# Starting the shared expert's first gate/up product and the router split inside the output-projection block, with new PSUM banks for that product and a new opening order for the experts block

A Trainium2 kernel in raw Bass, reviewed for correctness before it was run.

## The reference

~~~python
import math
import jax, jax.numpy as jnp
from jax import lax
import numpy as np
D_MODEL = 1024
BATCH = 1
SEQ = 512
DEPTH = 1
CHUNK = 64
PLE_DIM = 256
SG_BLOCK = 128
SG_GROUPS = 4
SG_WIDTH = 512
SG_GROUP_CH = SG_WIDTH // SG_GROUPS
SB_HEADS = 8
SB_HEAD_DIM = 64
SB_WIDTH = SB_HEADS * SB_HEAD_DIM
SB_QBLOCK = 128
IN_SIZES = (SG_WIDTH, SG_WIDTH, SB_WIDTH, SB_WIDTH, SB_WIDTH, D_MODEL, D_MODEL)
IN_PROJ_WIDTH = 2 * SG_WIDTH + 3 * SB_WIDTH + 2 * D_MODEL
IN_SPLITS = (SG_WIDTH, 2 * SG_WIDTH, 2 * SG_WIDTH + SB_WIDTH, 2 * SG_WIDTH + 2 * SB_WIDTH,
             2 * SG_WIDTH + 3 * SB_WIDTH, 2 * SG_WIDTH + 3 * SB_WIDTH + D_MODEL)
N_EXPERTS = 64
N_GROUPS = 8
TOPK_GROUPS = 4
TOP_K = 8
EXPERT_FF = 256
SHARED_FF = 256
ROUTED_SCALE = 2.5
MOE_BLOCK = 128
LN_EPS = 1e-5
DEEPNORM_ALPHA = (2.0 * DEPTH) ** 0.25
DEEPNORM_BETA = (8.0 * DEPTH) ** -0.25
kernel_name = "hybrid_sgmlp_stickbreak_moe_deepnorm"
def layer_norm(x, g, b):
    xf = x.astype(jnp.float32)
    mu = jnp.mean(xf, axis=-1, keepdims=True)
    xc = xf - mu
    var = jnp.mean(jnp.square(xc), axis=-1, keepdims=True)
    y = xc * lax.rsqrt(var + LN_EPS)
    return (y * g.astype(jnp.float32) + b.astype(jnp.float32)).astype(x.dtype)
def spatial_gating(u, v, ln_g, ln_b, w_s, b_s):
    bsz, seq, _ = u.shape
    nb = seq // SG_BLOCK
    v = layer_norm(v, ln_g, ln_b).reshape(bsz, nb, SG_BLOCK, SG_GROUPS, SG_GROUP_CH)
    pos = jnp.arange(SG_BLOCK)
    mask = (pos[None, :] // CHUNK) <= (pos[:, None] // CHUNK)
    w = jnp.where(mask[None], w_s, jnp.zeros_like(w_s))
    s = jnp.einsum('gij,bnjgc->bnigc', w, v) + b_s.T[None, None, :, :, None]
    return u * s.reshape(bsz, seq, SG_WIDTH)
def stick_breaking_attention(q, k, v):
    bsz, seq, _, _ = q.shape
    q = q.transpose(0, 2, 1, 3)
    k = k.transpose(0, 2, 1, 3)
    v = v.transpose(0, 2, 1, 3)
    scale = 1.0 / math.sqrt(SB_HEAD_DIM)
    outs = []
    for blk in range(seq // SB_QBLOCK):
        lo = blk * SB_QBLOCK
        hi = lo + SB_QBLOCK
        z = jnp.einsum('bhqd,bhkd->bhqk', q[:, :, lo:hi], k[:, :, :hi]).astype(jnp.float32) * scale
        t_idx = lo + jnp.arange(SB_QBLOCK)[:, None]
        s_idx = jnp.arange(hi)[None, :]
        causal = s_idx < t_idx
        log_1m = jnp.where(causal, jax.nn.log_sigmoid(-z), 0.0)
        tail = lax.cumsum(log_1m, axis=3, reverse=True) - log_1m
        a = jnp.where(causal, jnp.exp(jax.nn.log_sigmoid(z) + tail), 0.0)
        outs.append(jnp.einsum('bhqk,bhkd->bhqd', a.astype(v.dtype), v[:, :, :hi]))
    o = jnp.concatenate(outs, axis=2)
    return o.transpose(0, 2, 1, 3).reshape(bsz, seq, SB_WIDTH)
def moe_ffn(x, router_w, router_bias, w_gate, w_up, w_down, sh_gate, sh_up, sh_down):
    bsz, seq, dm = x.shape
    n_tok = bsz * seq
    xf = x.reshape(n_tok, dm)
    scores = jax.nn.sigmoid((xf @ router_w).astype(jnp.float32))
    sel = scores + router_bias.astype(jnp.float32)
    grp = jnp.sum(lax.top_k(sel.reshape(n_tok, N_GROUPS, N_EXPERTS // N_GROUPS), 2)[0], axis=-1)
    _, gidx = lax.top_k(grp, TOPK_GROUPS)
    gmask = jnp.any(gidx[:, :, None] == jnp.arange(N_GROUPS)[None, None, :], axis=1)
    emask = jnp.repeat(gmask, N_EXPERTS // N_GROUPS, axis=1)
    _, eidx = lax.top_k(jnp.where(emask, sel, -jnp.inf), TOP_K)
    wsel = jnp.take_along_axis(scores, eidx, axis=1)
    wsel = wsel / jnp.sum(wsel, axis=-1, keepdims=True) * ROUTED_SCALE
    n_assign = n_tok * TOP_K
    flat_e = eidx.reshape(n_assign).astype(jnp.int32)
    flat_tok = jnp.repeat(jnp.arange(n_tok, dtype=jnp.int32), TOP_K)
    flat_w = wsel.reshape(n_assign)
    order = jnp.argsort(flat_e)
    sorted_e = flat_e[order]
    counts = jnp.bincount(flat_e, length=N_EXPERTS).astype(jnp.int32)
    starts = jnp.cumsum(counts) - counts
    padded = (counts + MOE_BLOCK - 1) // MOE_BLOCK * MOE_BLOCK
    pad_ends = jnp.cumsum(padded)
    pad_starts = pad_ends - padded
    dest = pad_starts[sorted_e] + jnp.arange(n_assign, dtype=jnp.int32) - starts[sorted_e]
    n_blocks = n_assign // MOE_BLOCK + N_EXPERTS
    n_rows = n_blocks * MOE_BLOCK
    row_tok = jnp.full((n_rows,), n_tok, jnp.int32).at[dest].set(flat_tok[order])
    row_w = jnp.zeros((n_rows,), jnp.float32).at[dest].set(flat_w[order])
    block_e = jnp.minimum(jnp.searchsorted(pad_ends, jnp.arange(n_blocks, dtype=jnp.int32) * MOE_BLOCK,
                                           side='right'), N_EXPERTS - 1)
    x_pad = jnp.concatenate([xf, jnp.zeros((1, dm), xf.dtype)], axis=0)
    def expert_block(args):
        tok, e = args
        xb = x_pad[tok]
        hb = jax.nn.silu(xb @ w_gate[e]) * (xb @ w_up[e])
        return hb @ w_down[e]
    yb = lax.map(expert_block, (row_tok.reshape(n_blocks, MOE_BLOCK), block_e))
    yb = yb.reshape(n_rows, dm) * row_w[:, None].astype(yb.dtype)
    routed = jax.ops.segment_sum(yb, row_tok, num_segments=n_tok + 1)[:n_tok]
    shared = (jax.nn.silu(xf @ sh_gate) * (xf @ sh_up)) @ sh_down
    return (routed + shared).reshape(bsz, seq, dm)
def setup_inputs(seed: int = 0) -> dict:
    key = jax.random.key(seed)
    ks = jax.random.split(key, 26)
    L = DEPTH
    D = D_MODEL
    def nrm(k, shape, scale):
        return jax.random.normal(k, shape, jnp.float32) * scale
    return {
        "x": nrm(ks[0], (BATCH, SEQ, D), 1.0),
        "p": nrm(ks[1], (DEPTH, BATCH, SEQ, PLE_DIM), 1.0),
        "ln_in_g": 1.0 + nrm(ks[2], (D,), 0.02),
        "ln_in_b": nrm(ks[3], (D,), 0.02),
        "w_in": nrm(ks[4], (L, D, IN_PROJ_WIDTH), D ** -0.5),
        "sg_ln_g": 1.0 + nrm(ks[5], (L, SG_WIDTH), 0.02),
        "sg_ln_b": nrm(ks[6], (L, SG_WIDTH), 0.02),
        "sg_w_s": nrm(ks[7], (L, SG_GROUPS, SG_BLOCK, SG_BLOCK), SG_BLOCK ** -0.5),
        "sg_b_s": 1.0 + nrm(ks[8], (L, SG_GROUPS, SG_BLOCK), 0.1),
        "w_branch_a": nrm(ks[9], (L, SG_WIDTH, D), SG_WIDTH ** -0.5),
        "w_branch_b": nrm(ks[10], (L, SB_WIDTH, D), SB_WIDTH ** -0.5),
        "w_out": nrm(ks[11], (L, D, D), D ** -0.5 * DEEPNORM_BETA),
        "ln1_g": 1.0 + nrm(ks[12], (L, D), 0.02),
        "ln1_b": nrm(ks[13], (L, D), 0.02),
        "router_w": nrm(ks[14], (L, D, N_EXPERTS), D ** -0.5),
        "router_bias": nrm(ks[15], (L, N_EXPERTS), 0.01),
        "moe_w_gate": nrm(ks[16], (L, N_EXPERTS, D, EXPERT_FF), D ** -0.5),
        "moe_w_up": nrm(ks[17], (L, N_EXPERTS, D, EXPERT_FF), D ** -0.5),
        "moe_w_down": nrm(ks[18], (L, N_EXPERTS, EXPERT_FF, D), EXPERT_FF ** -0.5 * DEEPNORM_BETA),
        "sh_w_gate": nrm(ks[19], (L, D, SHARED_FF), D ** -0.5),
        "sh_w_up": nrm(ks[20], (L, D, SHARED_FF), D ** -0.5),
        "sh_w_down": nrm(ks[21], (L, SHARED_FF, D), SHARED_FF ** -0.5 * DEEPNORM_BETA),
        "ple_w_proj": nrm(ks[22], (L, PLE_DIM, D), PLE_DIM ** -0.5 * DEEPNORM_BETA),
        "ple_w_gate": nrm(ks[23], (L, D, D), D ** -0.5),
        "ln2_g": 1.0 + nrm(ks[24], (L, D), 0.02),
        "ln2_b": nrm(ks[25], (L, D), 0.02),
    }
def reference(x, p, ln_in_g, ln_in_b, w_in, sg_ln_g, sg_ln_b, sg_w_s, sg_b_s, w_branch_a, w_branch_b,
              w_out, ln1_g, ln1_b, router_w, router_bias, moe_w_gate, moe_w_up, moe_w_down,
              sh_w_gate, sh_w_up, sh_w_down, ple_w_proj, ple_w_gate, ln2_g, ln2_b):
    bsz, seq, _ = x.shape
    h = layer_norm(x, ln_in_g, ln_in_b)
    for i in range(DEPTH):
        proj = h @ w_in[i]
        u, v_sg, q, k, v_sb, g_a, g_b = jnp.split(proj, IN_SPLITS, axis=-1)
        y_a = spatial_gating(jax.nn.gelu(u), jax.nn.gelu(v_sg), sg_ln_g[i], sg_ln_b[i], sg_w_s[i], sg_b_s[i])
        y_b = stick_breaking_attention(q.reshape(bsz, seq, SB_HEADS, SB_HEAD_DIM),
                                       k.reshape(bsz, seq, SB_HEADS, SB_HEAD_DIM),
                                       v_sb.reshape(bsz, seq, SB_HEADS, SB_HEAD_DIM))
        merged = jax.nn.sigmoid(g_a) * (y_a @ w_branch_a[i]) + jax.nn.sigmoid(g_b) * (y_b @ w_branch_b[i])
        h = layer_norm(DEEPNORM_ALPHA * h + merged @ w_out[i], ln1_g[i], ln1_b[i])
        r = DEEPNORM_ALPHA * h + moe_ffn(h, router_w[i], router_bias[i], moe_w_gate[i], moe_w_up[i],
                                         moe_w_down[i], sh_w_gate[i], sh_w_up[i], sh_w_down[i])
        r = r + jax.nn.sigmoid(r @ ple_w_gate[i]) * (p[i] @ ple_w_proj[i])
        h = layer_norm(r, ln2_g[i], ln2_b[i])
    return h
_drawn_inputs = setup_inputs
def setup_inputs(seed=0):
    import zlib
    import numpy as np
    out = dict(_drawn_inputs(seed))
    spreads = {}
    factors = {'sg_ln_g': 3.49, 'sg_ln_b': 3.434, 'ln2_g': 2.854, 'ln2_b': 2.807}
    for name, (base, spread) in spreads.items():
        noise = np.random.default_rng([zlib.crc32(name.encode()), seed]).standard_normal(out[name].shape)
        drawn = base * np.exp(spread * noise) if base else spread * noise
        out[name] = __import__('jax').numpy.asarray(drawn.astype(out[name].dtype))
    for name, factor in factors.items():
        out[name] = (out[name] * factor).astype(out[name].dtype)
    return out
~~~

## The kernel before

This version passed the check below.

Parts that the change does not touch are left out, as marked.

~~~python
from contextlib import ExitStack
import concourse.bass as bass
from concourse import mybir
P = 128
D = 1024
SEQ = 512
NT = SEQ // P
KD = D // P
SG = 512
SGG = 4
HEADS = 8
HD = 64
NE = 64
NGRP = 8
FF = 256
PLE = 256
LN_EPS = 1e-5
ALPHA = 2.0 ** 0.25
ROUTED_SCALE = 2.5
SLOTS = 96
FAR = 4096.0
HC = 2048
NSPLIT = 4
NRAW = 2
DENSE_PIECES = 26
# ... lines 26 to 30 left out
ALU = mybir.AluOpType
ACT = mybir.ActivationFunctionType
AX = mybir.AxisListType.X
KB = 1024
# ... lines 35 to 123 left out
def set_constants(nc, m, pool, base_set, constants_set):
    nc.gpsimd.memset(m.ident[:], 0.0).then_inc(base_set, 1)
    nc.gpsimd.memset(m.ident_bf[:], 0.0).then_inc(base_set, 1)
    nc.gpsimd.memset(m.future_bf[:], 0.0).then_inc(base_set, 1)
    nc.gpsimd.memset(m.earlier_bf[:], 1.0).then_inc(base_set, 1)
    nc.gpsimd.memset(m.ones_bf[:], 1.0).then_inc(base_set, 1)
    nc.gpsimd.memset(m.lower_grp[:], 1.0).then_inc(base_set, 1)
    nc.gpsimd.memset(m.eps[:], LN_EPS).then_inc(base_set, 1)
    pool.wait_ge(base_set, 7)
    for eye in (m.ident, m.ident_bf):
# ... lines 134 to 149 left out
class NormSemaphores:
    def __init__(self, nc, ctx):
        def sem(name):
            return ctx.enter_context(nc.semaphore(f"norm_{name}"))
# ... lines 154 to 160 left out
class RowNorm:
# ... lines 162 to 169 left out
    def store(self, sp, t, rows):
        sp.wait_ge(self.s.normed, self.before + t + 1)
        sp.dma_start(rows[t * P:(t + 1) * P, :], self.m.x[:, t]).then_inc(self.s.rows_out, 16)
    def stored(self, sp):
        sp.wait_ge(self.s.rows_out, 16 * (self.before + NT))
    def chained(self, dve, ins):
        self.s.links += 1
# ... lines 177 to 183 left out
    def deviate(self, act, t):
        act.wait_ge(self.s.moments, self.before + t + 1)
        deviation(self.nc, self.m, t).then_inc(self.s.rooted, 1)
    def finish(self, dve, t):
        dve.wait_ge(self.s.rooted, self.before + t + 1)
        scale_and_shift(self.nc, self.m, lambda ins: self.chained(dve, ins), t).then_inc(self.s.stats_done, 1)
    def centre(self, act, t):
        m = self.m
        act.wait_ge(self.s.stats_done, self.before + t + 1)
        self.nc.scalar.activation(m.x[:, t], m.x[:, t], ACT.Identity, bias=m.nmr[:, t],
                                  scale=m.rstd[:, t]).then_inc(self.s.scaled, 1)
    def gain(self, dve, t):
        m = self.m
        if t == 0:
            dve.wait_ge(self.s.affine_in, self.affine_count)
        dve.wait_ge(self.s.scaled, self.before + t + 1)
        self.nc.vector.tensor_tensor(m.x[:, t], m.x[:, t], m.ln_g[:], ALU.mult).then_inc(self.s.gained, 1)
    def shift(self, eng, t, unit=None):
        m = self.m
        if t == 0:
            eng.wait_ge(self.s.affine_in, self.affine_count)
        eng.wait_ge(self.s.gained, self.before + t + 1)
        (unit or self.nc.gpsimd).tensor_tensor(m.x[:, t], m.x[:, t], m.ln_b[:], ALU.add).then_inc(self.s.normed, 1)
    def view(self, t):
        b = self.banks[t % len(self.banks)]
        return self.ps[:, b:b + 2].rearrange("p b (k n) -> p (b k) n", n=P)
    def turn(self, pe, t):
        b = self.banks[t % len(self.banks)]
        pe.wait_ge(self.s.normed, self.before + t + 1)
        if t >= len(self.banks):
            pe.wait_ge(self.s.lo_done, self.before + t + 1 - len(self.banks))
        for k in range(KD):
            last = self.nc.tensor.transpose(self.ps[:, b + k // 4, (k % 4) * P:(k % 4 + 1) * P],
                                            self.m.x[:, t, k::KD], self.m.ident[:])
        last.then_inc(self.s.turned, 1)
    def high_part(self, act, t):
        act.wait_ge(self.s.turned, self.before + t + 1)
        self.nc.scalar.activation(self.m.act_hi[:, :, t * P:(t + 1) * P], self.view(t),
                                  ACT.Copy).then_inc(self.s.hi_done, 1)
    def low_part(self, dve, t):
        m = self.m
        dve.wait_ge(self.s.hi_done, self.before + t + 1)
        self.nc.vector.tensor_tensor(m.act_lo[:, :, t * P:(t + 1) * P], self.view(t),
                                     m.act_hi[:, :, t * P:(t + 1) * P].bitcast(F32),
                                     ALU.subtract).then_inc(self.s.lo_done, 1)
def dense_pieces(a):
    def columns(w, k, c, half):
# ... lines 231 to 246 left out
class WeightRing:
    def __init__(self, nc, m, ctx, tag, pieces, raw):
        self.nc, self.m, self.pieces, self.raw = nc, m, pieces, raw
        self.slots = len(raw)
        self.loaded = [ctx.enter_context(nc.semaphore(f"{tag}_loaded{i}")) for i in range(self.slots)]
        self.hi_split = ctx.enter_context(nc.semaphore(f"{tag}_hi_split"))
        self.lo_split = ctx.enter_context(nc.semaphore(f"{tag}_lo_split"))
        self.freed = {}
    def load(self, sp, i):
        if i >= self.slots:
            sp.wait_ge(self.lo_split, i - self.slots + 1)
        dst = self.raw[i % self.slots].rearrange("p (k n) -> p k n", n=512)
        src = self.pieces[i]
# ... lines 260 to 264 left out
    def loads_of(self, i):
        return 16 * sum(1 + isinstance(self.pieces[j], tuple) for j in range(i % self.slots, i + 1, self.slots))
    def split_hi(self, act, i):
        act.wait_ge(self.loaded[i % self.slots], self.loads_of(i))
        if i >= NSPLIT:
            act.wait_ge(*self.freed[i - NSPLIT])
        self.nc.scalar.activation(self.m.w_hi[:, i % NSPLIT], self.raw[i % self.slots],
                                  ACT.Copy).then_inc(self.hi_split, 1)
    def split_lo(self, eng, i, unit=None):
        eng.wait_ge(self.hi_split, i + 1)
        (unit or self.nc.vector).tensor_tensor(self.m.w_lo[:, i % NSPLIT], self.raw[i % self.slots],
                                     self.m.w_hi[:, i % NSPLIT].bitcast(F32),
                                     ALU.subtract).then_inc(self.lo_split, 1)
    def ready(self, pe, i):
        pe.wait_ge(self.lo_split, i + 1)
    def hi(self, i):
        return self.m.w_hi[:, i % NSPLIT].rearrange("p (k n) -> p k n", n=512)
# ... lines 282 to 298 left out
class FirstExperts:
    def __init__(self, nc, m, ctx, a, acc_odd_dram):
        def sem(name):
            return ctx.enter_context(nc.semaphore(f"moe_{name}"))
# ... lines 303 to 316 left out
    def clear(self, pool, q):
        self.nc.gpsimd.memset(self.m.xg[q][:], 0.0).then_inc(self.cleared, 1)
    def store_zeros(self, pool):
        pool.wait_ge(self.cleared, 1)
        for t in range(NT):
            self.nc.gpsimd.dma_start(self.acc_odd[t * P:(t + 1) * P, :], self.m.xg[0][:]).then_inc(self.put[1], 16)
class MergedTurn:
    BANKS = (3, 5)
    def __init__(self, nc, m, ps, ctx):
        self.nc, self.m, self.ps = nc, m, ps
        self.turned, self.hi_done, self.lo_done, self.rows_in = (
            ctx.enter_context(nc.semaphore(f"merged_{n}")) for n in ("turned", "hi_done", "lo_done", "rows_in"))
# ... lines 329 to 331 left out
    def turn(self, pe, t):
        if t >= 2:
            pe.wait_ge(self.lo_done, t - 1)
        b = self.BANKS[t % 2]
        for k in range(KD):
# ... lines 337 to 342 left out
    def low_part(self, dve, t):
        dve.wait_ge(self.hi_done, t + 1)
        self.nc.vector.tensor_tensor(self.m.act_lo[:, :, t * P:(t + 1) * P], self.view(t),
                                     self.m.act_hi[:, :, t * P:(t + 1) * P].bitcast(F32),
                                     ALU.subtract).then_inc(self.lo_done, 1)
def mix_block(nc, m, ps, norm_semaphores, a, h0, ring, merged_turn):
    MAIN, SIDE, Z, TURN, YB = (0, 1), 2, (3, 4), (5, 6), 7
    NA = NT * HEADS
    with ExitStack() as ctx:
        def sem(name):
            return ctx.enter_context(nc.semaphore(f"mix_{name}"))
# ... lines 354 to 365 left out
        chain, base_set, constants_set = sem("chain"), sem("base_set"), sem("constants_set")
        s_norm = norm_semaphores
        norm = RowNorm(nc, m, ps, s_norm, banks=(3, 5))
        for c in range(5):
# ... lines 370 to 374 left out
        SPLIT_AFTER_STEP = {13: (14,), 15: (15,), 16: (16,), 29: (17,), 31: (18, 19)}
        SPLIT_AFTER_GATE = {10: (20,), 11: (21,), 12: (22,)}
# ... lines 377 to 406 left out
        def _(pe):
# ... lines 408 to 443 left out
            for t in range(NT):
                pe.wait_ge(s_norm.lo_done, t + 1)
                rows_unit(t, 0, t)
            pe.wait_ge(small_in, 64)
# ... lines 448 to 574 left out
        def _(act):
# ... lines 576 to 617 left out
            def gate(g):
                act.wait_ge(gate_sum, g + 1)
                if g >= 2:
                    act.wait_ge(merged, g - 1)
                nc.scalar.activation(m.gate[:, g % 2], ps[:, MAIN[g % 2]], ACT.Sigmoid).then_inc(gate_ready, 1)
            for s in range(NA + 3):
                if s < NA:
# ... lines 625 to 656 left out
        def _(dve):
# ... lines 658 to 695 left out
            def copy_out(u, dst):
                dve.wait_ge(projected, u + 1)
                nc.vector.tensor_copy(dst, ps[:, MAIN[u % 2]]).then_inc(copied, 1)
            def gate_u(t):
                dve.wait_ge(gated, t + 1)
# ... lines 701 to 770 left out
            for g in range(8, 16):
# ... lines 772 to 774 left out
                if g == 14:
                    ring.split_lo(dve, 23)
                    merged_turn.low_part(dve, 0)
            merged_turn.low_part(dve, 1)
def out_block(nc, m, ps, norm_semaphores, a, h0, h1, ring, merged_turn, routing, early):
    MAIN = (2, 7)
    FIRST = DENSE_PIECES - 4
    with ExitStack() as ctx:
        def sem(name):
            return ctx.enter_context(nc.semaphore(f"out_{name}"))
        summed, added = sem("summed"), sem("added")
        for half in range(2):
            ring.freed[FIRST + half], ring.freed[FIRST + 2 + half] = (summed, 2 * NT - 1), (summed, 2 * NT)
        norm = RowNorm(nc, m, ps, norm_semaphores, banks=(0,))
        block = ctx.enter_context(nc.Block())
        @block.sync
        def _(sp):
            norm.load_affine(sp, a["ln1_g"][0], a["ln1_b"][0])
            routing.load_router(sp)
            early.load_gate_up(sp, Expert(0, 0, 0))
            ring.load(sp, FIRST + 4)
            sp.wait_ge(merged_turn.lo_done, NT)
            early.load_gate_up(sp, Expert(0, 0, 1))
            ring.load(sp, FIRST + 5)
            for t in range(NT):
                norm.store(sp, t, h1)
            norm.stored(sp)
        @block.tensor
        def _(pe):
            for u in range(2 * NT):
                t, c = divmod(u, 2)
                if c == 0:
                    pe.wait_ge(merged_turn.lo_done, t + 1)
                if u >= 2:
                    pe.wait_ge(added, u - 1)
                for kk in range(KD):
                    i = FIRST + 2 * c + kk // 4
                    if t == 0 and kk % 4 == 0:
                        ring.ready(pe, i)
                    last = product3(nc, ps[:, MAIN[u % 2]], m.act_hi[:, kk, t * P:(t + 1) * P],
                                    m.act_lo[:, kk, t * P:(t + 1) * P], ring.hi(i)[:, kk % 4],
                                    ring.lo(i)[:, kk % 4], kk == 0, kk == KD - 1)
                last.then_inc(summed, 1)
                if c == 1:
                    if t + 2 < NT:
                        merged_turn.turn(pe, t + 2)
                    if t >= 1:
                        norm.turn(pe, t - 1)
            norm.turn(pe, NT - 1)
        @block.scalar
        def _(act):
            ring.split_hi(act, FIRST + 2)
            ring.split_hi(act, FIRST + 3)
            for t in range(NT):
                if t + 2 < NT:
                    merged_turn.high_part(act, t + 2)
                if t >= 1:
                    norm.high_part(act, t - 1)
                norm.deviate(act, t)
                norm.centre(act, t)
            routing.split_router_high(act)
            ring.split_hi(act, FIRST + 4)
            ring.split_hi(act, FIRST + 5)
            norm.high_part(act, NT - 1)
        @block.vector
        def _(dve):
            ring.split_lo(dve, FIRST + 2)
            ring.split_lo(dve, FIRST + 3)
            dve.wait_ge(merged_turn.rows_in, 16 * NT)
            for t in range(NT):
                for c in range(2):
                    u = 2 * t + c
                    dve.wait_ge(summed, u + 1)
                    row = m.x[:, t, c * 512:(c + 1) * 512]
                    last = nc.vector.scalar_tensor_tensor(out=row, in0=row, scalar=ALPHA, in1=ps[:, MAIN[u % 2]],
                                                          op0=ALU.mult, op1=ALU.add).then_inc(added, 1)
                dve.wait_ge(added, 2 * t + 2)
                norm.statistics(dve, t)
                if t + 2 < NT:
                    merged_turn.low_part(dve, t + 2)
                norm.finish(dve, t)
                if t >= 1:
                    norm.low_part(dve, t - 1)
                norm.gain(dve, t)
            dve.wait_ge(norm_semaphores.normed, norm.before + NT - 1)
            norm.shift(dve, NT - 1, nc.vector)
            routing.split_router_low(dve)
            ring.split_lo(dve, FIRST + 4)
            ring.split_lo(dve, FIRST + 5)
            norm.low_part(dve, NT - 1)
        @block.gpsimd
        def _(pool):
            for t in range(NT - 1):
                norm.shift(pool, t)
                if t == 1:
                    early.clear(pool, 0)
                    early.store_zeros(pool)
class Routing:
    LOGIT, SCORE, MAIN, POS, ALL = 0, 3, (1, 2), 6, 7
    TURN, SUM = (4, 3), (5, 1)
    GU_PIECE = DENSE_PIECES
    def __init__(self, nc, m, ps, ctx, a, ring, acc_dram, acc_odd_dram):
        def sem(name):
            return ctx.enter_context(nc.semaphore(f"route_{name}"))
        self.nc, self.m, self.ps, self.a, self.ring = nc, m, ps, a, ring
        self.acc, self.acc_odd = acc_dram, acc_odd_dram
        self.router_in, self.down_in = sem("router_in"), sem("down_in")
        self.router_hi, self.router_split, self.logits, self.logits_out, self.logits_turned, self.scored = (
            sem("router_hi"), sem("router_split"), sem("logits"), sem("logits_out"), sem("logits_turned"), sem("scored"))
        self.picked, self.counted, self.peak_ready = sem("picked"), sem("counted"), sem("peak_ready")
        self.gu_sum, self.silu_out, self.h_ready = sem("gu_sum"), sem("silu_out"), sem("h_ready")
        self.turned, self.hT_ready, self.summed, self.acc_ready = (sem("turned"), sem("hT_ready"), sem("summed"),
                                                                   sem("acc_ready"))
        self.chain, self.index_base = sem("chain"), sem("index_base")
        self.links = 0
    def load_router(self, sp):
        m, a = self.m, self.a
        sp.dma_start(m.router[:], a["router_w"][0].rearrange("(p k) n -> p k n", p=P)).then_inc(self.router_in, 16)
        sp.dma_start(m.r_bias[:], a["router_bias"][0].partition_broadcast(P)).then_inc(self.router_in, 16)
    def load_down(self, sp):
        sp.dma_start(self.m.sh_down[:], self.a["sh_w_down"][0].rearrange("(p j) n -> p (j n)", p=P)) \
          .then_inc(self.down_in, 16)
    def set_tags(self, pool):
        nc, m = self.nc, self.m
        for t in range(NT):
            nc.gpsimd.memset(m.tags[:, t, :, 0:1], float(t * P))
            nc.gpsimd.iota(m.tags[:, t, :, 1:2], pattern=[[0, NE], [0, 1]], base=0, channel_multiplier=1,
                           allow_small_or_imprecise_dtypes=True)
            last = nc.gpsimd.memset(m.tags[:, t, :, 2:3], -FAR)
        last.then_inc(self.index_base, 1)
    def store_rows(self, pool, put):
        for t in range(NT):
            pool.wait_ge(self.acc_ready, t + 1)
            self.nc.gpsimd.dma_start(self.acc[t * P:(t + 1) * P, :], self.m.x[:, t]).then_inc(put, 16)
    def score(self, pe):
        nc, m, ps = self.nc, self.m, self.ps
        pe.wait_ge(self.router_split, 1)
        for k in range(KD):
            last = product3(nc, ps[0:NE, self.LOGIT], m.r_hi[:, k], m.r_lo[:, k], m.act_hi[:, k], m.act_lo[:, k],
                            k == 0, k == KD - 1)
        last.then_inc(self.logits, 1)
    def turn_scores(self, pe):
        nc, m, ps = self.nc, self.m, self.ps
        pe.wait_ge(self.logits_out, 1)
        for t in range(NT):
            last = nc.tensor.transpose(ps[:, self.SCORE, t * NE:(t + 1) * NE], m.logit[0:NE, t * P:(t + 1) * P],
                                       m.ident[0:NE, 0:NE])
        last.then_inc(self.logits_turned, 1)
    def gate_up(self, pe, t):
        nc, m, ps, ring = self.nc, self.m, self.ps, self.ring
        if t >= 2:
# ... lines 926 to 951 left out
    def down(self, pe, t):
# ... lines 953 to 963 left out
        last.then_inc(self.summed, 1)
    def split_router_high(self, act):
        act.wait_ge(self.router_in, 32)
        self.nc.scalar.activation(self.m.r_hi[:], self.m.router[:], ACT.Copy).then_inc(self.router_hi, 1)
    def sigmoid(self, act):
        act.wait_ge(self.logits_turned, 1)
        self.nc.scalar.activation(self.m.score[:],
                                  self.ps[:, self.SCORE, 0:NT * NE].rearrange("p (t e) -> p t e", e=NE),
                                  ACT.Sigmoid).then_inc(self.scored, 1)
    def silu(self, act, t):
        act.wait_ge(self.gu_sum, t + 1)
        self.nc.scalar.activation(self.m.sh_h[:, t], self.ps[:, self.MAIN[t % 2], 0:FF],
# ... lines 976 to 981 left out
    def chained(self, dve, ins):
        self.links += 1
        ins.then_inc(self.chain, 1)
        dve.wait_ge(self.chain, self.links)
    def split_router_low(self, dve):
        m = self.m
        dve.wait_ge(self.router_hi, 1)
        self.nc.vector.tensor_tensor(m.r_lo[:], m.router[:], m.r_hi[:].bitcast(F32),
                                     ALU.subtract).then_inc(self.router_split, 1)
    def copy_logits(self, dve):
        nc, m = self.nc, self.m
        dve.wait_ge(self.logits, 1)
        nc.vector.tensor_copy(m.logit[0:NE, :], self.ps[0:NE, self.LOGIT]).then_inc(self.logits_out, 1)
    def pick(self, dve):
        nc, m = self.nc, self.m
# ... lines 997 to 1049 left out
    def place(self, dve):
# ... lines 1051 to 1057 left out
        dve.wait_ge(self.peak_ready, 1)
    def times_up(self, dve, t):
        dve.wait_ge(self.silu_out, t + 1)
        self.nc.vector.tensor_tensor(self.m.sh_h[:, t], self.m.sh_h[:, t], self.ps[:, self.MAIN[t % 2], FF:2 * FF],
# ... lines 1062 to 1068 left out
def experts_block(nc, m, ps, a, h1, acc_dram, acc_odd_dram, CAP, early, routing, embedding):
    GU, HT, XT, Y, TAGS = (0, 1), 2, 3, 5, 7
    LEAD = 2
    LEAD4 = 4
    ROUNDS = -(-SEQ // CAP)
    QUADS = NE // 4
    STORES = NT - 1
    w_down = a["moe_w_down"][0]
    with ExitStack() as ctx:
        def sem(name):
            return ctx.enter_context(nc.semaphore(f"moe_{name}"))
# ... lines 1080 to 1141 left out
        def _(pe):
# ... lines 1143 to 1154 left out
            def turn_x(x):
# ... lines 1156 to 1160 left out
                last.then_inc(x_turned, 1)
            def gate_up(x, half):
                pe.wait_ge(gu_lo, 2 * x.it + half + 1 + 2 * LEAD)
                if half == 0:
# ... lines 1165 to 1188 left out
                        rows, cols = slice(j * CAP, (j + 1) * CAP), slice(j * D + c * 512, j * D + (c + 1) * 512)
                        last = product3(nc, ps[0:CAP, Y + c], m.hT_hi[:, x.b, rows], m.hT_lo[:, x.b, rows],
                                        m.dn_hi[:, x.b, cols], m.dn_lo[:, x.b, cols], j == 0, j == 1)
                last.then_inc(y_sum, 1)
            def body(r):
                with pe.If(r > 0):
                    for q in range(4):
                        locate(Expert(r, 0, q))
                    turn_x(Expert(r, 0, 0))
                def step(x, at=99):
                    if at == 1:
                        pe.wait_ge(routing.acc_ready, NT)
                    if at != 0:
                        turn_h(x.next(-1))
                    gate_up(x, 0)
                    if not -4 <= at <= -1:
                        locate(x.next(4))
                    gate_up(x, 1)
                    if at != -1:
                        turn_x(x.next(1))
                    if at != 0:
                        down(x.next(-1))
                all_experts(pe, r, step)
                turn_h(Expert(r, QUADS - 1, 3))
                down(Expert(r, QUADS - 1, 3))
            routing.score(pe)
            routing.turn_scores(pe)
            routing.gate_up(pe, 0)
            routing.gate_up(pe, 1)
            routing.count(pe)
            routing.gate_up(pe, 2)
            locate(Expert(0, 0, 0))
            locate(Expert(0, 0, 1))
            routing.gate_up(pe, 3)
            locate(Expert(0, 0, 2))
            locate(Expert(0, 0, 3))
            routing.turn_h(pe, 0)
            routing.turn_h(pe, 1)
            for t in range(NT):
                routing.down(pe, t)
                if t + 2 < NT:
                    routing.turn_h(pe, t + 2)
            turn_x(Expert(0, 0, 0))
            rounds(pe, body)
            embedding.tensor(pe)
        @block.scalar
        def _(act):
            def split(x, half):
                act.wait_ge(gu_in[x.b][half], 32 * x.turn2)
                act.wait_ge(gu_sum if half else half_used, x.it - 2 + 1 + LEAD)
                nc.scalar.activation(m.w_hi[:, 2 * x.b + half], m.gu_raw[:, 2 * x.b + half],
                                     ACT.Copy).then_inc(gu_hi, 1)
            def split_down(x):
                act.wait_ge(dn_in[x.b], 16 * x.turn2)
                act.wait_ge(y_sum, x.it - 2 + 1 + LEAD)
                nc.scalar.activation(m.dn_hi[:, x.b], m.dn_raw[:, x.b], ACT.Copy).then_inc(dn_hi, 1)
            def split_x(x):
                act.wait_ge(x_turned, x.it + 1 + LEAD4)
                nc.scalar.activation(m.xgT_hi[:, x.b].rearrange("p (c n) -> p c n", c=2), x_banks(),
                                     ACT.Copy).then_inc(x_hi, 1)
            def silu(x):
                act.wait_ge(gu_sum, x.it + 1 + LEAD)
                nc.scalar.activation(m.silu[0:CAP, x.b], ps[0:CAP, GU[x.b], 0:FF], ACT.Silu).then_inc(silu_out, 1)
            def split_hT(x):
                act.wait_ge(h_turned, x.it + 1)
# ... lines 1254 to 1256 left out
                act.wait_ge(put[x.b], 16 * (x.turn2 + STORES))
                nc.scalar.activation(m.y[x.b][0:CAP].rearrange("p (c n) -> p c n", n=512), ps[0:CAP, Y:Y + 2],
                                     ACT.Copy,
                                     scale=m.found[0:CAP, bass.ds(x.e, 1), 1:2].rearrange("p o c -> p (o c)")) \
                  .then_inc(y_ready, 1)
            def body(r):
                with act.If(r > 0):
                    for q in range(2):
                        split(Expert(r, 0, q), 0)
                        split(Expert(r, 0, q), 1)
                    split_x(Expert(r, 0, 0))
                def step(x, at=99):
                    if at != 0:
                        split_hT(x.next(-1))
                    if at not in (0, -1):
                        split(x.next(1), 0)
                        split(x.next(1), 1)
                    silu(x)
                    if at != -1:
                        split_x(x.next(1))
                    split_down(x)
                    if at != 0:
                        scale_y(x.next(-1))
                all_experts(act, r, step)
                split_hT(Expert(r, QUADS - 1, 3))
                scale_y(Expert(r, QUADS - 1, 3))
            act.sem_inc(y_ready, LEAD)
            split(Expert(0, 0, 0), 0)
            routing.sigmoid(act)
            split(Expert(0, 0, 0), 1)
            for t in range(NT):
                routing.silu(act, t)
            split(Expert(0, 0, 1), 0)
            routing.copy_hT(act, 0)
            routing.copy_hT(act, 1)
            split(Expert(0, 0, 1), 1)
            routing.copy_hT(act, 2)
            routing.copy_hT(act, 3)
            split_x(Expert(0, 0, 0))
            rounds(act, body)
            embedding.scalar(act)
        @block.vector
        def _(dve):
            def one_hot(x):
                dve.wait_ge(located, x.it - 1 + LEAD)
                nc.vector.tensor_tensor(m.onehot[:, x.b],
                                        m.slots[:, bass.ds(x.r * CAP, CAP)].unsqueeze(1).to_broadcast([P, NT, CAP]),
                                        m.slot_of[:, :, bass.ds(x.e, 1)].to_broadcast([P, NT, CAP]),
                                        ALU.is_equal).then_inc(hot_ready, 1)
            def find(x):
                dve.wait_ge(located, x.it + 1 + LEAD)
                nc.vector.tensor_reduce(m.found[0:CAP, bass.ds(x.e, 1), :].rearrange("p o c -> p (o c)"),
                                        ps[0:CAP, TAGS, 0:6].rearrange("p (c x) -> p c x", x=3),
                                        AX, ALU.add).then_inc(found, 1)
                dve.wait_ge(found, x.it + 1 + LEAD)
                dve.wait_ge(x_turned, x.it - 4 + 1 + LEAD4)
                nc.vector.tensor_scalar(m.get_idx[x.q][0:CAP],
                                        m.found[0:CAP, bass.ds(x.e, 1), 0:1].rearrange("p o c -> p (o c)"),
# ... lines 1315 to 1328 left out
            def split_x(x):
                dve.wait_ge(x_hi, x.it + 1)
                nc.vector.tensor_tensor(m.xgT_lo[:, x.b].rearrange("p (c n) -> p c n", c=2), x_banks(),
                                        m.xgT_hi[:, x.b].bitcast(F32).rearrange("p (c n) -> p c n", c=2),
                                        ALU.subtract).then_inc(x_lo, 1)
            def times_up(x):
                dve.wait_ge(silu_out, x.it + 1)
                nc.vector.tensor_tensor(m.h[0:CAP, x.b], m.silu[0:CAP, x.b], ps[0:CAP, GU[x.b], FF:2 * FF],
                                        ALU.mult).then_inc(h_ready, 1)
            def split_hT(x):
# ... lines 1339 to 1341 left out
            def body(r):
# ... lines 1343 to 1351 left out
                def step(x, at=99):
                    if at != 0:
                        split_hT(x.next(-1))
                    if at not in (0, -1):
                        split(x.next(1), 0)
                    if not -4 <= at <= -1:
                        find(x.next(4))
                    if at not in (0, -1):
                        split(x.next(1), 1)
                    times_up(x)
                    if at != -1:
                        split_x(x.next(1))
                    if at == 0:
                        dve.wait_ge(put[0], 16 * NT)
                    split_down(x)
                    if at != -1:
                        put_list(x)
                    if not -5 <= at <= -1:
                        one_hot(x.next(5))
                all_experts(dve, r, step)
                split_hT(Expert(r, QUADS - 1, 3))
                put_list(Expert(r, QUADS - 1, 3))
            dve.sem_inc(found, LEAD)
            dve.sem_inc(x_lo, LEAD)
            dve.sem_inc(h_ready, LEAD)
            dve.sem_inc(gu_lo, 2 * LEAD)
            dve.sem_inc(dn_lo, LEAD)
            dve.sem_inc(hT_lo, LEAD)
            dve.sem_inc(located, LEAD)
            routing.copy_logits(dve)
            routing.pick(dve)
            routing.times_up(dve, 0)
            routing.weigh(dve)
            routing.place(dve)
            routing.times_up(dve, 1)
            one_hot(Expert(0, 0, 0))
            one_hot(Expert(0, 0, 1))
            find(Expert(0, 0, 0))
            one_hot(Expert(0, 0, 2))
            find(Expert(0, 0, 1))
            one_hot(Expert(0, 0, 3))
            routing.times_up(dve, 2)
            routing.times_up(dve, 3)
            find(Expert(0, 0, 2))
            find(Expert(0, 0, 3))
            one_hot(Expert(0, 0, 4))
            dve.wait_ge(gu_lo, 2 + 2 * LEAD)
            split(Expert(0, 0, 1), 0)
            routing.add_rows(dve, 0)
            split(Expert(0, 0, 1), 1)
            for t in range(1, NT):
                routing.add_rows(dve, t)
            split_x(Expert(0, 0, 0))
            rounds(dve, body)
            embedding.vector(dve)
        @block.gpsimd
        def _(pool):
            last_token = pool.to_reg(SEQ - 1)
            def gather(x, clear=4):
# ... lines 1411 to 1413 left out
                pool.wait_ge(cleared, clear)
                nc.gpsimd.indirect_dma_start(out=m.xg[x.q][0:CAP], out_offset=None, in_=h1,
                                             in_offset=bass.IndirectOffsetOnAxis(ap=m.get_idx[x.q][0:CAP], axis=0),
                                             bounds_check=last_token, oob_is_err=False).then_inc(got[x.q], 16)
            def scatter(x):
# ... lines 1419 to 1422 left out
                pool.wait_ge(cleared, 4)
                nc.gpsimd.indirect_dma_start(out=(acc_dram, acc_odd_dram)[x.b],
                                             out_offset=bass.IndirectOffsetOnAxis(ap=m.put_idx[x.b][0:CAP], axis=0),
                                             in_=m.y[x.b][0:CAP], in_offset=None, bounds_check=last_token,
                                             oob_is_err=False, compute_op=ALU.add).then_inc(put[x.b], 16)
            def split(x, half):
                pool.wait_ge(gu_hi, 2 * x.it + half + 1)
                nc.gpsimd.tensor_tensor(m.w_lo[:, 2 * x.b + half], m.gu_raw[:, 2 * x.b + half],
                                        m.w_hi[:, 2 * x.b + half].bitcast(F32), ALU.subtract).then_inc(gu_lo, 1)
            def body(r):
# ... lines 1433 to 1460 left out
class Embedding:
    MAIN, TURN, PT = (0, 1), (3, 5), (2, 7)
    def __init__(self, nc, m, ps, ctx, norm_semaphores, a, acc_dram, acc_odd_dram, out):
        def sem(name):
            return ctx.enter_context(nc.semaphore(f"ple_{name}"))
        self.nc, self.m, self.ps, self.a, self.norm_semaphores = nc, m, ps, a, norm_semaphores
        self.acc, self.out = (acc_dram, acc_odd_dram), out
        w = a["ple_w_gate"][0].rearrange("(p k) n -> p k n", p=P)
# ... lines 1469 to 1477 left out
    def begin(self):
        self.norm = RowNorm(self.nc, self.m, self.ps, self.norm_semaphores)
    def turned_view(self, t):
        b = self.TURN[t % 2]
# ... lines 1482 to 1489 left out
    def sync(self, sp):
# ... lines 1491 to 1501 left out
        self.norm.stored(sp)
    def gpsimd(self, pool):
        nc, m = self.nc, self.m
        pool.sem_inc(self.scattered, 1)
        self.ring.split_lo(pool, 0, nc.gpsimd)
        for t in range(NT):
            pool.wait_ge(self.rows_in[t], 32)
            nc.gpsimd.tensor_tensor(m.x[:, t], m.x[:, t], m.x_odd[t // 2][:, t % 2], ALU.add).then_inc(self.row_sum, 1)
        for t in range(NT - 1):
            self.norm.shift(pool, t)
    def tensor(self, pe):
        nc, m, ps, ring, MAIN = self.nc, self.m, self.ps, self.ring, self.MAIN
        def turn(t):
            pe.wait_ge(self.row_sum, t + 1)
            if t >= 2:
                pe.wait_ge(self.lo_done, t - 1)
            b = self.TURN[t % 2]
            for k in range(KD):
# ... lines 1520 to 1543 left out
        for u in range(2 * NT):
# ... lines 1545 to 1549 left out
            if c == 0:
                pe.wait_ge(self.lo_done, t + 1)
            for kk in range(KD):
                i = 2 * c + kk // 4
# ... lines 1554 to 1589 left out
    def vector(self, dve):
        nc, m, ps, ring = self.nc, self.m, self.ps, self.ring
        def low_part(t):
            dve.wait_ge(self.hi_done, t + 1)
            nc.vector.tensor_tensor(m.act_lo[:, :, t * P:(t + 1) * P], self.turned_view(t),
                                    m.act_hi[:, :, t * P:(t + 1) * P].bitcast(F32),
                                    ALU.subtract).then_inc(self.lo_done, 1)
        for t in range(NT):
            for c in range(2):
                dve.wait_ge(self.p_sum, 2 * t + c + 1)
                nc.vector.tensor_copy(m.pp[:, t, c * 512:(c + 1) * 512], ps[:, self.MAIN[c]]).then_inc(self.p_out, 1)
            if t == 2:
                dve.wait_ge(ring.lo_split, 1)
                ring.split_lo(dve, 1)
        low_part(0)
# ... lines 1605 to 1607 left out
        for t in range(NT):
# ... lines 1609 to 1622 left out
            self.norm.gain(dve, t)
        dve.wait_ge(self.norm_semaphores.normed, self.norm.before + NT - 1)
        self.norm.shift(dve, NT - 1, nc.vector)
def encoder_block(nc, a, out, CAP=SLOTS):
    h0 = nc.dram_tensor("h0_rows", [SEQ, D], F32, kind="Internal").ap()
    h1 = nc.dram_tensor("h1_rows", [SEQ, D], F32, kind="Internal").ap()
    acc_dram = nc.dram_tensor("residual_rows", [SEQ, D], F32, kind="Internal").ap()
    acc_odd_dram = nc.dram_tensor("odd_rows", [SEQ, D], F32, kind="Internal").ap()
    m = Memory(nc, (nc.sbuf_base + 31) // 32 * 32, CAP)
    with ExitStack() as ctx:
        ps = ctx.enter_context(nc.psum_tensor("ps", [P, 8, 512], F32))
# ... lines 1634 to 1642 left out
_INS = ["x", "p", "ln_in_g", "ln_in_b", "w_in", "sg_ln_g", "sg_ln_b", "sg_w_s", "sg_b_s", "w_branch_a", "w_branch_b",
        "w_out", "ln1_g", "ln1_b", "router_w", "router_bias", "moe_w_gate", "moe_w_up", "moe_w_down", "sh_w_gate",
        "sh_w_up", "sh_w_down", "ple_w_proj", "ple_w_gate", "ln2_g", "ln2_b"]
def kernel(**inputs):
# ... lines 1647 to 1652 left out
    for name in _INS:
        v = _np.ascontiguousarray(inputs[name])
        arrays[f"in_{name}"] = v
        args[name] = nc.dram_tensor(f"in_{name}", v.shape, _mybir.dt.from_np(v.dtype), kind="ExternalInput").ap()
    out = nc.dram_tensor("out_h", [1, SEQ, D], F32, kind="ExternalOutput").ap()
# ... lines 1658 to 1661 left out
~~~

## The change

The tail of `out_block` leaves the tensor engine waiting on the last tile's norm. This version fills that wait by splitting the router and the shared expert's gate/up weights earlier and issuing `routing.gate_up(pe, 0)` before the last norm transpose. The second weight piece's low part moves to GpSimd, and `Routing.MAIN` becomes `(5, 2)` so the early product stays clear of the norm's banks 0 and 1. The experts block then opens with `silu(0)` and `times_up(0)`, and `gate_up(2)` moves ahead of `count`.

~~~diff
--- before.py
+++ after.py
@@ -819,23 +819,28 @@
                     if t + 2 < NT:
                         merged_turn.turn(pe, t + 2)
                     if t >= 1:
                         norm.turn(pe, t - 1)
+            ring.ready(pe, FIRST + 4)
+            ring.ready(pe, FIRST + 5)
+            pe.wait_ge(norm_semaphores.lo_done, norm.before + 1)
+            routing.gate_up(pe, 0)
             norm.turn(pe, NT - 1)
         @block.scalar
         def _(act):
             ring.split_hi(act, FIRST + 2)
             ring.split_hi(act, FIRST + 3)
             for t in range(NT):
                 if t + 2 < NT:
                     merged_turn.high_part(act, t + 2)
+                if t == NT - 1:
+                    routing.split_router_high(act)
+                    ring.split_hi(act, FIRST + 4)
+                    ring.split_hi(act, FIRST + 5)
                 if t >= 1:
                     norm.high_part(act, t - 1)
                 norm.deviate(act, t)
                 norm.centre(act, t)
-            routing.split_router_high(act)
-            ring.split_hi(act, FIRST + 4)
-            ring.split_hi(act, FIRST + 5)
             norm.high_part(act, NT - 1)
         @block.vector
         def _(dve):
             ring.split_lo(dve, FIRST + 2)
@@ -843,8 +848,11 @@
             dve.wait_ge(merged_turn.rows_in, 16 * NT)
             for t in range(NT):
                 for c in range(2):
                     u = 2 * t + c
+                    if u == 2 * NT - 1:
+                        routing.split_router_low(dve)
+                        ring.split_lo(dve, FIRST + 4)
                     dve.wait_ge(summed, u + 1)
                     row = m.x[:, t, c * 512:(c + 1) * 512]
                     last = nc.vector.scalar_tensor_tensor(out=row, in0=row, scalar=ALPHA, in1=ps[:, MAIN[u % 2]],
                                                           op0=ALU.mult, op1=ALU.add).then_inc(added, 1)
@@ -857,21 +865,20 @@
                     norm.low_part(dve, t - 1)
                 norm.gain(dve, t)
             dve.wait_ge(norm_semaphores.normed, norm.before + NT - 1)
             norm.shift(dve, NT - 1, nc.vector)
-            routing.split_router_low(dve)
-            ring.split_lo(dve, FIRST + 4)
-            ring.split_lo(dve, FIRST + 5)
             norm.low_part(dve, NT - 1)
         @block.gpsimd
         def _(pool):
             for t in range(NT - 1):
                 norm.shift(pool, t)
                 if t == 1:
                     early.clear(pool, 0)
                     early.store_zeros(pool)
+            pool.wait_ge(ring.lo_split, FIRST + 5)
+            ring.split_lo(pool, FIRST + 5, nc.gpsimd)
 class Routing:
-    LOGIT, SCORE, MAIN, POS, ALL = 0, 3, (1, 2), 6, 7
+    LOGIT, SCORE, MAIN, POS, ALL = 0, 3, (5, 2), 6, 7
     TURN, SUM = (4, 3), (5, 1)
     GU_PIECE = DENSE_PIECES
     def __init__(self, nc, m, ps, ctx, a, ring, acc_dram, acc_odd_dram):
         def sem(name):
@@ -1212,12 +1219,11 @@
                 turn_h(Expert(r, QUADS - 1, 3))
                 down(Expert(r, QUADS - 1, 3))
             routing.score(pe)
             routing.turn_scores(pe)
-            routing.gate_up(pe, 0)
             routing.gate_up(pe, 1)
+            routing.gate_up(pe, 2)
             routing.count(pe)
-            routing.gate_up(pe, 2)
             locate(Expert(0, 0, 0))
             locate(Expert(0, 0, 1))
             routing.gate_up(pe, 3)
             locate(Expert(0, 0, 2))
@@ -1280,12 +1286,13 @@
                 all_experts(act, r, step)
                 split_hT(Expert(r, QUADS - 1, 3))
                 scale_y(Expert(r, QUADS - 1, 3))
             act.sem_inc(y_ready, LEAD)
+            routing.silu(act, 0)
             split(Expert(0, 0, 0), 0)
             routing.sigmoid(act)
             split(Expert(0, 0, 0), 1)
-            for t in range(NT):
+            for t in range(1, NT):
                 routing.silu(act, t)
             split(Expert(0, 0, 1), 0)
             routing.copy_hT(act, 0)
             routing.copy_hT(act, 1)
@@ -1377,11 +1384,11 @@
             dve.sem_inc(gu_lo, 2 * LEAD)
             dve.sem_inc(dn_lo, LEAD)
             dve.sem_inc(hT_lo, LEAD)
             dve.sem_inc(located, LEAD)
+            routing.times_up(dve, 0)
             routing.copy_logits(dve)
             routing.pick(dve)
-            routing.times_up(dve, 0)
             routing.weigh(dve)
             routing.place(dve)
             routing.times_up(dve, 1)
             one_hot(Expert(0, 0, 0))
~~~

## The check

The check is the build for the chip, then a run in the instruction-level simulator with its race detector on. The run must end, and the outputs must be finite and agree with the reference within bounds. The ways it can end:

A. it passes
B. a data race: two accesses to the same memory (SBUF, PSUM or DRAM) that nothing orders, a PSUM bank conflict among them
C. a semaphore race: a wait that different increments can meet, or an increment or clear that is not ordered with a wait and can change what the wait sees
D. deadlock or hang: instructions wait on each other for ever, whether the build finds the cycle, the simulator stops, or the run times out
E. NaN or inf turns up in an output or on the way
F. wrong values: finite, but they differ from the reference by more than the check allows
G. a read of memory that was never written or still holds another tile's data, or an access out of bounds
H. the build refuses the kernel: no space, an operand or instruction that the hardware rules do not allow, or a check of the builder such as low-precision accumulation
I. the chip stops the program with an error

## The review, before the run

**Bank 5 in `out_block`.** `MergedTurn.BANKS = (3, 5)` puts turns 1 and 3 in banks 5 and 6. The last readers are `merged_turn.high_part(act, 3)` and then `low_part(dve, 3)`. PE waits for `merged_turn.lo_done >= 4` at u=6, before the new product. Banks 2 and 7 (projection) and 0 and 1 (norm) are disjoint from 5. Safe.

**Weight slots.** `FIRST` is 22, so pieces 26 and 27 take slots 2 and 3, which held pieces 22 and 23. Those are last read at u=6. `split_hi` waits for `(summed, 7)`, and the low splits follow through `hi_split`. Safe.

**`lo_split` with two incrementers.** DVE brings it to 27 with piece 26. Pool waits for 27, then for `hi_split >= 28`, and makes it 28. PE waits for 27 and then 28. SP's load waits are 25 and 26. No wait can be met by the wrong increment. `Embedding` already uses the same handoff.

**Deadlock at t=3 in `out_block`.**
- ACT's early splits need `summed >= 7`. PE's u=6 needs `added >= 5`, which DVE gives at u=4.
- DVE stops before u=7 for `router_hi` and `hi_split >= 27`. Both come from ACT before `deviate(3)`.
- PE's u=7 needs `added >= 6`, already given at t=2.
- `norm.turn(2)` needs Pool's shift of tile 2, which precedes Pool's new wait.
- `norm.turn(3)` now follows `gate_up(0)`. That product needs `lo_split` 28 and `lo_done >= before + 1`, and neither depends on tile 3's transpose.
- SP's load of piece 27 needs `merged_turn.lo_done` 4 and `lo_split` 26, both earlier.

No cycle.

**Inputs of `gate_up(0)`.** It reads only token columns 0..127. `low_part(0)` completes them and the `lo_done` wait covers them.

**Experts block, order.** `silu(0)` needs `gu_sum >= 1`, already given. `times_up(0)` then raises `h_ready`, which releases `gate_up(2)` into bank 5. This assumes the elided wait under `if t >= 2` is on `h_ready`. `gate_up(3)` reuses bank 2 after `times_up(1)`. `gu_sum` and `silu_out` still rise in tile order. Expert 1's split into slots 2 and 3 still follows `silu(3)`.

**Bank 5 again: `down(0)`.** This is a new overlap. `SUM = (5, 1)` appears to mean pairs 5/6 and 1/2, so `down(0)` overwrites the bank that `gate_up(2)` filled. The wait in `turn_h(1)` is left out, so it is not relied on here for `times_up(2)`. An order comes from `locate(Expert(0, 0, 3))`, earlier on PE. `find` always reads `ps[0:CAP, TAGS, 0:6]`, so `locate(3)` has to wait for `find(2)`. DVE issues `find(2)` after `times_up(2)` and `times_up(3)`. The Trainium skill's PSUM page makes the DVE queue strict FIFO. The old version had the same chain for `times_up(3)` in bank 2 before `down(1)`, and it passed.

**Other banks.** Score uses 0, turned scores 3, counts 6 and 7, hidden turns 4 and 3. None meets 5 or 2 at the wrong time. `acc_ready >= NT` still guards experts' use of banks 1, 2, 5 and 6.

**Between blocks.** `score` waits only for `router_split` yet reads all of `act_lo`, so the passing version already relied on the block's closing barrier. Moving `router_split` earlier does not weaken that.

**SBUF overlays.** The layout is elided and evidently tight. `r_hi` and `r_lo` are now written before tile 3's norm finishes. `sh_h` is now written before `score` and `turn_scores` finish reading `r_hi`, `r_lo` and `logit`. An overlay among these would now race. Nothing shown suggests one.

**Operands and numerics.** GpSimd's split touches SBUF only, and the same subtraction already runs there for the experts. The arithmetic is unchanged.

Least trusted: bank 5 between `times_up(2)` and `down(0)`, then the hidden place of `sh_h`.

A 79%, B 11%, C 2%, D 3%, E 1%, F 2%, G 1%, H 1%, I 0%.

Forecast: A.

## The result

The version passed the check.

## An earlier try

An earlier version of this change failed with a data race:

~~~text
PsumBankConflict: PSUM bank conflict (core 0): PE WRITE(ps) and the earlier Activation READ(ps) both use PSUM bank 1, partitions 0-31, and nothing orders them: the earlier instruction is Activation instruction #190 and engine PE is only synchronized with Activation instructions through #189. Two engines may not access one 2048-byte PSUM bank within the same 32-partition quadrant at the same time, reads included and whether or not their bytes overlap (here partitions 0-127 on Activation and 0-127 on PE): the bank is one single-ported RAM per partition and the hardware does not arbitrate. On trn2 the NEFF runs to completion and NRT reports TRAINIUM_NC_ERROR_TYPE_PSUM_COLLISION (NRT_EXEC_COMPLETED_WITH_ERR, code 1004), a colliding read can return corrupted data and a colliding Activation or DVE write is mostly dropped; measured for every pairing of a PE write, an Activation read or write and a DVE read or write in one block, clean across quadrants and across banks. Order the two with a semaphore wait, or put them on different banks. (neuron-cc's scheduler fences such pairs, in a pass concourse does not run; Tile serializes the accesses to each PSUM bank.)
[cut]
~~~

From that version to this one:

~~~diff
--- before.py
+++ after.py
@@ -871,19 +871,19 @@
         def _(pool):
             for t in range(NT - 1):
                 norm.shift(pool, t)
                 if t == 1:
                     early.clear(pool, 0)
                     early.store_zeros(pool)
             pool.wait_ge(ring.lo_split, FIRST + 5)
             ring.split_lo(pool, FIRST + 5, nc.gpsimd)
 class Routing:
-    LOGIT, SCORE, MAIN, POS, ALL = 0, 3, (1, 2), 6, 7
+    LOGIT, SCORE, MAIN, POS, ALL = 0, 3, (5, 2), 6, 7
     TURN, SUM = (4, 3), (5, 1)
     GU_PIECE = DENSE_PIECES
     def __init__(self, nc, m, ps, ctx, a, ring, acc_dram, acc_odd_dram):
         def sem(name):
             return ctx.enter_context(nc.semaphore(f"route_{name}"))
         self.nc, self.m, self.ps, self.a, self.ring = nc, m, ps, a, ring
         self.acc, self.acc_odd = acc_dram, acc_odd_dram
         self.router_in, self.down_in = sem("router_in"), sem("down_in")
         self.router_hi, self.router_split, self.logits, self.logits_out, self.logits_turned, self.scored = (
~~~

## Which parts matter

Each of these was run through the same check:

- the change without its part at lines 823 to 823 (from `norm.turn(pe, NT - 1)`) of the kernel before: deadlocked ("DeadlockException: Deadlock detected! / simulate(): machine quiescent with 55 timeline(s) still parked — deadlock: /   core 0 I-3184: parked on SemWait { wait: SyncWait { sync_type: semaphore, id: 216, ant_name: Some("moe_gu_lo"), wait_mode: sem_ge_imm, wait_value: Some(5), wait_reg: None }, receive_overhead_ns: 0 }")
- the change without its part at lines 831 to 837 (from `if t >= 1:`) of the kernel before: deadlocked ("DeadlockException: Deadlock detected! / simulate(): machine quiescent with 18 timeline(s) still parked — deadlock: /   core 0 I-2747: parked on SemWait { wait: SyncWait { sync_type: semaphore, id: 111, ant_name: Some("norm_normed"), wait_mode: sem_ge_imm, wait_value: Some(8), wait_reg: None }, receive_overhead_ns: 0 }")
- the change without its part at lines 872 to 873 (from `class Routing:`) of the kernel before: deadlocked ("DeadlockException: Deadlock detected! / simulate(): machine quiescent with 7 timeline(s) still parked — deadlock: /   core 0 I-3006: parked on SemWait { wait: SyncWait { sync_type: semaphore, id: 119, ant_name: Some("dense_lo_split"), wait_mode: sem_ge_imm, wait_value: Some(28), wait_reg: None }, receive_overhead_ns: 12 }")

## Why

**Bank of the early product.** `routing.gate_up(pe, 0)` now runs while the last norm tiles are in progress. `norm.turn(pe, 2)` fills banks 0 and 1 after u=7, and ACT and DVE read both banks through `self.ps[:, b:b + 2]`. PE's new wait, `pe.wait_ge(norm_semaphores.lo_done, norm.before + 1)`, covers tile 0 only. Tile 1 is covered by the wait inside `norm.turn(pe, 2)`; nothing covers tile 2. With these waits, the product can therefore be safe only in a bank the norm does not use.

The earlier try decides this. It differs in one line, with `MAIN` at `(1, 2)`, and stopped on "PE WRITE(ps) and the earlier Activation READ(ps) both use PSUM bank 1". The message says PE is synchronized "through #189" and the unordered read is #190. That fits the code. PE's `ring.ready(pe, FIRST + 5)` reaches ACT through Pool's wait on `hi_split` 28, which proves `ring.split_hi(act, FIRST + 5)`. ACT's next instruction is `norm.high_part(act, 2)`.

With `(5, 2)` the product goes to bank 5. Its last users in this block are the merged turns, and `pe.wait_ge(merged_turn.lo_done, t + 1)` at u=6 asks for 4, which covers turn 3.

**Second weight piece.** DVE takes `lo_split` to 27 with piece 26. Pool waits for 27 and then makes 28 with piece 27. With the Pool lines and the `MAIN` change left out together, the run deadlocked on "dense_lo_split", value 28. DVE's late split is gone too, so nothing else raises 28. PE waits for it just before the product, so this run says nothing about the bank.

**ACT's early splits.** DVE now calls `routing.split_router_low(dve)` before u=7, and `norm.statistics(dve, 3)` comes later on DVE. With the ACT part left out, ACT has `norm.deviate(act, 3)` first and `routing.split_router_high(act)` after `norm.centre(act, 3)`. DVE then waits for `router_hi`, which ACT raises only after statistics that DVE has not issued. That run deadlocked, with "norm_normed" 8 parked. The value fits SP's store of tile 3 if `norm.before` is 4. In the full change ACT raises `router_hi` before `deviate(act, 3)`.

**Opening of the experts block.** PE runs `routing.turn_scores(pe)` and then `routing.gate_up(pe, 1)`. DVE runs `routing.times_up(dve, 0)` and then `routing.copy_logits(dve)`. ACT runs `routing.silu(act, 0)` and then the first expert split. Without the early product PE waits in `turn_scores` for `logits_out`, which DVE gives only after `times_up(0)`. DVE waits for `silu_out`, and ACT waits for `gu_sum` 1, which PE would give only in `gate_up(1)`. The run without PE's part deadlocked with "moe_gu_lo" 5 parked. That fits: ACT never makes the first `gu_hi`, so `gu_lo` stays at its initial 4. In the full change `gu_sum` is already 1 on entry.

**What is not settled.** `gate_up(2)` fills bank 5, and `down(0)` appears to write it again. The pass shows no reported race there. The waits in `gate_up`, `turn_h`, `down` and `locate` are left out, so the chain through `find(2)` is inferred. The SBUF places of `r_hi`, `r_lo` and `sh_h` are also left out. No run isolates the move of `gate_up(2)` ahead of `count`: not run.

## On a chip

No chip run is shown, so numerical agreement and any time gained on silicon are open. GpSimd now subtracts two SBUF operands while DVE works on the norm, and the Trainium skill's SBUF page says such instructions can block each other on the shared port pair; that costs time and does not change values.

## The review in hindsight

The review was right. Two steps decided it. The first was naming bank 5's last readers and the wait on `merged_turn.lo_done >= 4`, with "Banks 2 and 7 (projection) and 0 and 1 (norm)" disjoint from it. The earlier try confirms that the bank choice carried the safety. The second was tracing u=7 engine by engine: "Both come from ACT before `deviate(3)`" is the order whose removal deadlocked.

One thing was left unsaid. Under inputs, the review said "the `lo_done` wait covers them" and stopped there. It did not add that this wait leaves tile 2's reads of banks 0 and 1 open, so that the old `MAIN` would have raced. The lines of `RowNorm.turn` and `view` show it. The review also put least trust in bank 5 between `times_up(2)` and `down(0)`. No run shown tests that place alone, and its waits are left out.

"`silu(0)` needs `gu_sum >= 1`, already given" was correct. It did not spell out that `times_up(0)` ahead of `copy_logits` becomes a cycle if the product is not already issued.

## What to carry to other kernels

When a matmul moves earlier, list every bank that another engine may still be reading or writing at its new place, and either keep the matmul's output out of that bank or find the wait that proves the access finished; a wait that covers the operands need not cover the bank. When work on one engine is hoisted above a wait, check that its producer on the other engine is hoisted above whatever depends on that work. Moves that rely on each other should be checked as a set: three runs here, each with one part left out, deadlocked.
